# A change to a kernel

A Trainium2 kernel in raw Bass. Each change is traced through the code before it is run; then its result is given, and at the end why.

## The inputs

From the reference program:

~~~python
D_MODEL = 1024
BATCH = 1
SEQ = 256
DEPTH = 2
N_MIXERS = 2
N_CONV_LAYERS = (DEPTH + 1) // 2
N_ATTN_LAYERS = DEPTH // 2
D_FF = 2816
CONV_WIDTH = 31
N_HEADS = 16
HEAD_DIM = D_MODEL // N_HEADS
D_ATTN = N_HEADS * HEAD_DIM
BLOCK_Q = 128
RMS_EPS = 1e-6
LN_EPS = 1e-5
_first_inputs = first_inputs
_narrow_inputs = first_inputs
DEPTH_2 = 1
MLA_HEADS = 8
MLA_NOPE = 128
MLA_ROPE = 64
MLA_V = 128
Q_LORA = 384
KV_LORA = 256
MOBA_HEADS = 8
MOBA_HD = 128
MOBA_BLOCK = 256
MOBA_TOPK = 3
MOBA_QCHUNK = 32
Q_BLOCK = 128
CONV_W = 3
ROPE_THETA = 10000.0
EPS = 1e-6
NEG = -1e30
N_BRANCH = 2
OFF_QLAT = 0
OFF_KVLAT = OFF_QLAT + Q_LORA
OFF_KPE = OFF_KVLAT + KV_LORA
OFF_MOBA = OFF_KPE + MLA_ROPE
OFF_GATE = OFF_MOBA + 3 * MOBA_HEADS * MOBA_HD
IN_COLS = OFF_GATE + N_BRANCH * D_MODEL
F32 = jnp.float32
DEPTH_3 = 1
ATT_HEADS = 8
ATT_HEAD_DIM = 64
ATT_QK_WIDTH = ATT_HEADS * 2 * ATT_HEAD_DIM
ATT_V_WIDTH = ATT_HEADS * 2 * ATT_HEAD_DIM
SSD_EXPAND = 2
SSD_HEAD_DIM = 64
def setup_inputs(seed=0):
    out = dict(first_inputs(seed))
    for name, value in second_inputs(seed + 1).items():
        if name != "x":
            out[name + "_2"] = value
    for name, value in third_inputs(seed + 2).items():
        if name != "x":
            out[name + "_3"] = value
    return out
def setup_inputs(seed=0):
    import zlib
    import numpy as np
    out = dict(_drawn_inputs(seed))
    spreads = {}
    factors = {'attn_norm_2': 8.0,
     'b_gate_2': 8.0,
     'q_norm_2': 8.0,
     'w_uq_2': 8.0,
     'kv_norm_2': 8.0,
     'w_o_mla_2': 2.685,
     'w_o_moba_2': 2.929,
     'ffn_norm_2': 8.0,
     'conv_b_2': 8.0,
     'conv_b_3': 3.359,
     'ssd_norm_w_3': 3.728,
     'lambda_q1_3': 3.079,
     'lambda_k1_3': 3.336,
     'lambda_q2_3': 3.204,
     'lambda_k2_3': 5.418,
     'subln_w_3': 8.0,
     'norm_ffn_w_3': 2.777,
     'b_group_router_3': 5.216,
     'b_expert_router_3': 8.0,
     'final_norm_w_3': 2.75}
    for name, (base, spread) in spreads.items():
        noise = np.random.default_rng([zlib.crc32(name.encode()), seed]).standard_normal(out[name].shape)
        drawn = base * np.exp(spread * noise) if base else spread * noise
        out[name] = jnp.asarray(drawn.astype(out[name].dtype))
    for name, factor in factors.items():
        out[name] = (out[name] * factor).astype(out[name].dtype)
    return out
~~~

## The kernel

This version passes the check below. Parts that the changes do not touch are left out, as marked.

~~~python
from contextlib import ExitStack
import numpy as np
import concourse.bass as bass
from concourse import mybir
P = 128
T = 2
S = T * P
DM = 1024
KC = DM // P
FF = 2816
FC = FF // P
NSLOT = 4
# ... lines 13 to 17 left out
SLOTS = 64
NBLK = NEXP + 2 * S // SLOTS
# ... lines 20 to 23 left out
def constant_columns():
# ... lines 25 to 39 left out
    return {
# ... lines 41 to 46 left out
        "iota": np.tile(np.arange(2 * S, dtype=np.float32), (P, 1)), "row": r[:, None], "slot": (r % SLOTS)[:, None],
# ... lines 48 to 86 left out
class Chain:
# ... lines 88 to 108 left out
    def enter(self, i, own, others):
        self.loop = (i, {self.sem.name: own, **{sem.name: n for sem, n in others}}, {})
# ... lines 111 to 134 left out
        self.wk = sb("wk", [P, 9216])
        self.ss = sb("ss", [P, 16])
        self.bank = ps("bank", [P, 8, 512])
        self.w_loaded = [self.sem(f"w_loaded{i}") for i in range(NSLOT)]
        self.w_used = self.sem("w_used")
# ... lines 140 to 174 left out
class Stage:
# ... lines 176 to 180 left out
    up = None
# ... lines 182 to 206 left out
    def freed(self, j, i=0):
        return i * NSLOT + self.u0 + j + 1
# ... lines 209 to 220 left out
class Setup(Stage):
# ... lines 222 to 250 left out
    def dve(self, dve, chain):
# ... lines 252 to 256 left out
        self.then.up.late = 1
        self.then.up.ahead(dve, chain)
        for n, (a, b) in enumerate((("final_g", "attn_norm_2"), ("final_norm_2", "norm_mix_w_3"))):
# ... lines 260 to 271 left out
class Norm(Stage):
# ... lines 273 to 315 left out
    def dve(self, dve, chain):
        k, nc = self.k, self.k.nc
        self.gather(dve, chain, 3)
        if self.up:
            self.up.take_turns(dve, chain)
# ... lines 321 to 402 left out
        for bank, of in ((5, self.fsq(0)), (4, self.sq(0))):
# ... lines 404 to 516 left out
class GatedUp(Stage):
# ... lines 518 to 530 left out
    def sp(self, sp):
        for j in range(self.UNITS):
# ... lines 533 to 535 left out
            sp.wait_ge(self.k.w_used, self.freed(j))
# ... lines 537 to 565 left out
    def act(self, act, chain):
        k, nc = self.k, self.k.nc
        for n in range(FC):
            act.wait_ge(self.scaled, self.at(self.scaled, n + 1))
            gate = self.t(n)[:, 0, :]
            nc.scalar.activation(gate, gate, ACT.Silu).then_inc(self.gate_ready, 1)
# ... lines 572 to 585 left out
class SevenUp(GatedUp):
# ... lines 587 to 596 left out
    def quarter(self, j, half, up):
        return self.k.slot(self.slot_of(j), 0, KC, 512)[:, 4 * half:4 * half + 4, up * 256:(up + 1) * 256]
# ... lines 599 to 663 left out
    def act(self, act, chain):
# ... lines 665 to 669 left out
        for n in range(FC):
# ... lines 671 to 673 left out
            gate = self.t(n)[:, 0, :]
            nc.scalar.activation(gate, gate, ACT.Silu).then_inc(self.gate_ready, 1)
# ... lines 676 to 719 left out
class ConvUp(GatedUp):
# ... lines 721 to 736 left out
    def gate(self, n):
# ... lines 738 to 741 left out
    def act(self, act, chain):
        k, nc = self.k, self.k.nc
        for n in range(FC):
# ... lines 745 to 747 left out
            nc.scalar.activation(self.gate(n), self.acc(n, 0), ACT.Silu).then_inc(self.gate_ready, 1)
    def dve(self, dve, chain):
        k, nc = self.k, self.k.nc
        norm = self.norm
        def unit(n):
            dve.wait_ge(self.gate_ready, n + 1)
            nc.vector.tensor_tensor(k.big[:, n, :], self.acc(n, 1), self.gate(n), ALU.mult).then_inc(self.hid_done, 1)
# ... lines 755 to 774 left out
class Project(Stage):
# ... lines 776 to 786 left out
    def sp(self, sp):
        for j in range(self.UNITS):
            n = min(4, self.chunks - 4 * j)
            sp.wait_ge(self.k.w_used, self.freed(j))
# ... lines 791 to 825 left out
    def dve(self, dve, chain):
# ... lines 827 to 832 left out
        if self.then.up:
            dve.wait_ge(k.w_used, self.used(0))
            self.then.up.ahead(dve, chain)
# ... lines 836 to 843 left out
class SevenDown(Project):
# ... lines 845 to 858 left out
    def sp(self, sp):
        for j in range(self.UNITS):
            n = self.n(j)
            sp.wait_ge(self.k.w_used, self.freed(j))
# ... lines 863 to 940 left out
    def dve(self, dve, chain):
# ... lines 942 to 948 left out
        if self.then.up:
            self.then.up.late = 1
            dve.wait_ge(k.w_used, self.used(self.UNITS - 3))
            self.then.up.ahead(dve, chain)
# ... lines 953 to 974 left out
class ConvModule(Stage):
# ... lines 976 to 1018 left out
    def sp(self, sp):
        w = self.k.arg["conv_w_pw1"][0]
        for j in range(4):
            parts = [(self.k.slot(self.slot_of(j), 0, KC, 512)[:, :, h * 256:(h + 1) * 256],
                               rows_of(w, h * DM + j * 256, 256)) for h in range(2)]
            sp.wait_ge(self.k.w_used, self.freed(j))
# ... lines 1025 to 1049 left out
        for c, taps, bank in ((6, range(self.TAPS), 4), (7, range(self.TAPS), 5),
                              (5, range(self.TAPS - self.SHARED, self.TAPS), 6)):
# ... lines 1052 to 1071 left out
    def act(self, act, chain):
# ... lines 1073 to 1108 left out
        chain(nc.scalar.activation(k.ss[:, 0:1], k.c("ones")[:, 0:1], ACT.Silu))
        for c in range(KC):
            act.wait_ge(self.scaled, c // 2 + 1)
            nc.scalar.activation(k.big[:, c, :], k.big[:, c, :], ACT.Silu,
# ... lines 1113 to 1166 left out
class Heads(Stage):
# ... lines 1168 to 1178 left out
    def sp(self, sp):
        for g in range(self.G):
# ... lines 1181 to 1183 left out
            sp.wait_ge(self.k.w_used, self.freed(g))
# ... lines 1185 to 1188 left out
    def project_qk(self, pe, g, bank=0):
# ... lines 1190 to 1513 left out
class Attentions(Stage):
# ... lines 1515 to 1521 left out
    def pe(self, pe):
# ... lines 1523 to 1532 left out
        for n, (part, g) in enumerate(self.heads):
# ... lines 1534 to 1544 left out
    def act(self, act, chain):
# ... lines 1546 to 1549 left out
        for n, (part, g) in enumerate(self.heads):
# ... lines 1551 to 1557 left out
    def dve(self, dve, chain):
# ... lines 1559 to 1563 left out
        for n, (part, g) in enumerate(self.heads):
# ... lines 1565 to 1571 left out
class Latent(Stage):
# ... lines 1573 to 1588 left out
    def sp(self, sp):
        w = self.k.arg["w_in_2"][0]
        parts = [(self.k.slot(self.slot_of(0), 0, KC, 512), rows_of(w, 0, 512))]
        sp.wait_ge(self.k.w_used, self.freed(0))
# ... lines 1593 to 1595 left out
        sp.wait_ge(self.k.w_used, self.freed(1))
# ... lines 1597 to 1674 left out
class Mla(Softmax):
# ... lines 1676 to 1687 left out
    def sp(self, sp):
        for j in range(self.UNITS):
# ... lines 1690 to 1695 left out
            sp.wait_ge(self.k.w_used, self.freed(j))
# ... lines 1697 to 1722 left out
        bank = self.qk_bank(g)
# ... lines 1724 to 1769 left out
class Merge(Stage):
# ... lines 1771 to 1800 left out
    def sp(self, sp):
        for j, (c, u) in enumerate(self.order):
            parts = [(self.view(j, n, src.shape[1]), rows_of(w, col, P)) for n, (_, src, w, col) in enumerate(self.parts(c)[u])]
            sp.wait_ge(self.k.w_used, self.freed(j))
# ... lines 1805 to 1814 left out
    def gate(self, pe, n):
        pe.wait_ge(self.loaded(0), self.loads(0))
        self.part(0, 0, n)
    def gates(self, pe):
        for n in range(2):
            self.gate(pe, n)
# ... lines 1821 to 1868 left out
    def act(self, act, chain):
        k, nc = self.k, self.k.nc
        for c in range(KC):
# ... lines 1872 to 1879 left out
            for h in range(2):
                kw = {"bias": k.p(self.bias, h * KC + c)} if self.bias else {}
                gate = k.wk[:, 2048 + (2 * (c % 2) + h) * S:2048 + (2 * (c % 2) + h + 1) * S]
# ... lines 1883 to 1886 left out
                nc.scalar.activation(gate, src, ACT.Sigmoid, **kw).then_inc(self.gate_ready, 1)
# ... lines 1888 to 1920 left out
class Angles(Stage):
# ... lines 1922 to 1943 left out
    def dve(self, dve, chain):
# ... lines 1945 to 1948 left out
        for n, (a, b) in enumerate((("lambda_q1_3", "lambda_k1_3"), ("lambda_q2_3", "lambda_k2_3"))):
# ... lines 1950 to 2043 left out
class StepSizes(Stage):
# ... lines 2045 to 2060 left out
    def sp(self, sp):
        parts = [(self.k.slot(self.slot_of(0), 0, KC, 32), rows_of(self.k.arg["w_in_3"][0], 9216, 32))]
        sp.wait_ge(self.k.w_used, self.freed(0))
# ... lines 2064 to 2097 left out
        chain(nc.scalar.activation(self.scratch(128, 64), self.scratch(64, 64), ACT.Exp, scale=-1.0))
        chain(nc.scalar.activation(self.scratch(128, 64), self.scratch(128, 64), ACT.Ln, bias=1.0), self.log_ready)
# ... lines 2100 to 2121 left out
class Ssd(Stage):
    G, R, D = 8, 4, 64
# ... lines 2124 to 2158 left out
    def sp(self, sp):
        w = self.k.arg["w_in_3"][0]
        for g in range(self.G):
# ... lines 2162 to 2165 left out
            sp.wait_ge(self.k.w_used, self.freed(2 * g))
# ... lines 2167 to 2169 left out
            sp.wait_ge(self.k.w_used, self.freed(2 * g + 1))
# ... lines 2171 to 2247 left out
    def act(self, act, chain):
# ... lines 2249 to 2257 left out
        def silu_z(g):
# ... lines 2259 to 2261 left out
            nc.scalar.activation(self.w4(self.ZS, 512), k.bank[:, 2, :], ACT.Silu).then_inc(self.z_silu, 1)
        def silu_x(g):
# ... lines 2264 to 2266 left out
            nc.scalar.activation(self.w4(self.SV, 1024), self.w4(self.CV, 1024), ACT.Silu).then_inc(self.conv_silu, 1)
# ... lines 2268 to 2391 left out
class Route(Stage):
# ... lines 2393 to 2407 left out
    def sp(self, sp):
# ... lines 2409 to 2411 left out
        sp.wait_ge(self.k.w_used, self.freed(0))
# ... lines 2413 to 2430 left out
        last = nc.tensor.matmul(k.bank[:, 6, 64:128], k.c("ones"), k.oh[:, 2, 0, :], start=False, stop=True, skip_group_check=True)
# ... lines 2432 to 2454 left out
    def dve(self, dve, chain):
        k, nc = self.k, self.k.nc
        v = nc.vector
        sm, wk = k.small, k.wk
# ... lines 2459 to 2484 left out
        ge = wk[:, 300:316].rearrange("p (t n) -> p t n", t=T)
        tt(ge, gl, bc(cols(4, 2), 8), ALU.subtract)
        chain(v.tensor_scalar(gscr, gsel, -1.0, 1e30, ALU.add, ALU.mult))
        for t in range(T):
            e4 = el[:, t, :].rearrange("p (g e) -> p g e", g=8)
            tt(e4, e4, gscr[:, t, :].rearrange("p (g e) -> p g e", e=1).to_broadcast([P, 8, 8]), ALU.add)
        scr = wk[:, 400:528].rearrange("p (t n) -> p t n", t=T)
        first_max(el, 64, cols(6, 2), k.oh[:, 0, :, :], scr)
        chain(v.scalar_tensor_tensor(el, k.oh[:, 0, :, :], -3e30, el, ALU.mult, ALU.add))
        first_max(el, 64, cols(8, 2), k.oh[:, 1, :, :], scr)
        tt(k.oh[:, 2, :, :], k.oh[:, 0, :, :], k.oh[:, 1, :, :], ALU.add, self.oh_ready)
        tt(cols(20, 2), cols(8, 2), cols(6, 2), ALU.subtract, self.exp_in)
        dve.wait_ge(self.rank_ready, 1)
        cnt = k.bank[:, 7, 0:64]
        nb, end, big = wk[:, 600:664], wk[:, 664:728], wk[:, 728:792]
        zero = wk[:, 928:992]
        chain.mark(v.memset(zero, 0.0))
        chain(v.tensor_scalar(nb, cnt, 0.5, None, ALU.is_gt))
        for n in range(1, S // SLOTS):
            chain(v.scalar_tensor_tensor(nb, cnt, n * SLOTS + 0.5, nb, ALU.is_gt, ALU.add))
        chain(v.tensor_tensor_scan(end, nb, zero, 0.0, ALU.add, ALU.add))
        chain(v.tensor_scalar(big, end, k.c("row"), None, ALU.is_le))
        chain(v.tensor_reduce(cols(1, 1), big, AX, ALU.add))
        chain(v.tensor_scalar(cols(0, 1), cols(1, 1), float(NEXP - 1), None, ALU.min), self.list_ready)
        chain(v.tensor_copy(k.rounds[0:1, 0:1], end[0:1, NEXP - 1:NEXP]))
        dve.wait_ge(self.row_ready, 1)
        chain(v.tensor_copy(k.eid[0:1, :], k.bank[0:1, 4, P:2 * P]), self.eid_ready)
        def every(row):
            return row.rearrange("p (t n) -> p t n", t=1).to_broadcast([P, T, NEXP])
        rank = k.bank[:, 6, 0:128].rearrange("p (t n) -> p t n", t=T)
        slots = wk[:, 800:928].rearrange("p (t n) -> p t n", t=T)
        ranks = k.drow[:, 0:128].rearrange("p (t n) -> p t n", t=T)
        tokens, counts = wk[:, 528:592], k.drow[:, 128:192]
        chain.mark(v.tensor_copy(ranks, rank))
        chain(v.tensor_copy(counts, cnt))
        chain(v.tensor_tensor_scan(tokens, counts, zero, 0.0, ALU.add, ALU.add))
        tt(tokens, tokens, counts, ALU.subtract)
        tt(slots, every(tokens), ranks, ALU.add)
        for c in range(2):
            tt(scr, slots, k.oh[:, c, :, :], ALU.mult)
            chain(v.tensor_reduce(k.pslot[:, 2 * c:2 * c + 2], scr, AX, ALU.add))
        self.experts.select(chain)
        first = wk[:, 400:464]
        tt(first, big, counts, ALU.mult)
        chain(v.tensor_reduce(cols(2, 1), first, AX, ALU.add))
        tt(first, big, end, ALU.mult)
        chain(v.tensor_reduce(cols(3, 1), first, AX, ALU.max))
        tt(cols(3, 1), k.c("row"), cols(3, 1), ALU.subtract)
        chain(v.scalar_tensor_tensor(cols(2, 1), cols(3, 1), float(SLOTS), cols(2, 1), ALU.mult, ALU.add), self.list_ready)
        tt(nb, end, nb, ALU.subtract)
        chain(v.scalar_tensor_tensor(slots, every(nb), float(SLOTS), ranks, ALU.mult, ALU.add))
        for c in range(2):
            tt(scr, slots, k.oh[:, c, :, :], ALU.mult)
            chain(v.tensor_reduce(k.dest[:, 2 * c:2 * c + 2], scr, AX, ALU.add))
        dve.wait_ge(self.exp_out, 1)
        chain(v.tensor_reduce(cols(10, 2), ge, AX, ALU.add))
        chain(v.tensor_scalar(cols(12, 2), cols(20, 2), 1.0, None, ALU.add))
        tt(cols(12, 2), cols(12, 2), cols(10, 2), ALU.mult)
        chain(v.reciprocal(k.wgt[:, 0:2], cols(12, 2)))
        tt(k.wgt[:, 2:4], k.wgt[:, 0:2], cols(20, 2), ALU.mult, self.dest_ready)
        dve.wait_ge(self.row_ready, 2)
        chain(v.tensor_copy(k.first[0:1, :], k.bank[0:1, 4, 2 * P:3 * P]), self.eid_ready)
class Experts(Stage):
    PIECES = 3
    fence = False
    def name_sems(self, sem):
        self.sel_ready = sem("sel_ready")
        self.xs_made = sem("xs_made")
        self.xs_taken = sem("xs_taken")
        self.xg_ready = sem("xg_ready")
        self.silu_ready = sem("silu_ready")
        self.hid_ready = sem("hid_ready")
        self.ht_ready = sem("ht_ready")
        self.ht_taken = sem("ht_taken")
        self.y_taken = sem("y_taken")
        self.gw_ready = sem("gw_ready")
        self.put_done = sem("put_done")
        self.x_summed = sem("x_summed")
        self.tail_chain = sem("tail_chain")
    def blocks(self, eng):
# ... lines 2565 to 2571 stand in the diff
    def arrived(self, eng, n, i):
        sem, count = self.landing(n)
        eng.wait_ge(sem, i * 16 + (count + 16))
    def landing(self, n):
        return self.k.w_loaded[n], (self.u0 - n + NSLOT - 1) // NSLOT * UNIT_INC
    def freed(self, i, n):
        return i * self.PIECES + (self.u0 + NSLOT + n)
    def w(self, base, n):
        return self.k.wk[:, base:base + n]
    def piece(self, n):
        return self.k.ring[:, n, :]
    def sorted_rows(self):
        return self.w(self.XS, KC * self.WIDE).rearrange("p (c n) -> p c n", c=KC)
    def window(self):
        return self.w(self.XG, KC * SLOTS).rearrange("p (c n) -> p c n", c=KC)
    def sp(self, sp):
        k = self.k
        sp.wait_ge(self.route.eid_ready, 1)
        with sp.Fori(0, self.blocks(sp)) as i:
            e = sp.value_load(k.eid[0:1, bass.ds(i, 1)], min_val=0, max_val=NEXP - 1)
            gate, up, down = (k.arg[name][0][bass.ds(e, 1), :, :].rearrange("e (p a) n -> p (e a n)", p=P)
                              for name in ("w_expert_gate_3", "w_expert_up_3", "w_expert_down_3"))
            for n, w in enumerate((gate, up, down)):
                sp.wait_ge(k.w_used, self.freed(i, n + 1 - self.PIECES))
                sp.dma_start(self.piece(n), w).then_inc(self.landing(n)[0], 16)
    def clear(self, pe):
        k, nc = self.k, self.k.nc
        pe.wait_ge(self.route.norm.xn_ready, 2)
        pe.wait_ge(self.y_taken, 1)
        pe.wait_ge(self.gw_ready, 1)
        for n in range(4):
            nc.tensor.matmul(k.bank[:, n, :], self.w(self.GW, P), self.w(self.Y, 512), start=True, stop=True,
                             skip_group_check=True)
    def gather(self, pe):
        k, nc = self.k, self.k.nc
        pe.wait_ge(self.route.norm.xn_ready, 1)
        pe.wait_ge(self.sel_ready, 1)
        for c in range(KC):
            if c >= 3:
                pe.wait_ge(self.xs_taken, c - 2)
            for t in range(T):
                last = nc.tensor.matmul(k.bank[:, 5 + c % 3, :], k.xn[:, t, c * P:(c + 1) * P], self.w(self.G + t * 512, 512),
                                        start=t == 0, stop=t == 1)
            last.then_inc(self.xs_made, 1)
    def take_sorted(self, act):
        k, nc = self.k, self.k.nc
        for c in range(KC):
            act.wait_ge(self.xs_made, c + 1)
            nc.scalar.activation(self.sorted_rows()[:, c, 0:2 * S], k.bank[:, 5 + c % 3, :], ACT.Copy,
                                 scale=k.p("norm_ffn_w_3 by row", c)).then_inc(self.xs_taken, 1)
    def put(self, pe, final=False):
        k, nc = self.k, self.k.nc
        gw, y = self.w(self.GW, S), self.w(self.Y, 512)
        for n in range(4):
            r = slice((n % 2) * SLOTS, (n % 2 + 1) * SLOTS)
            last = nc.tensor.matmul(k.bank[:, n, :], gw[r, (n // 2) * P:(n // 2 + 1) * P], y[r, :], start=False, stop=True,
                                    skip_group_check=True)
            if final:
                last.then_inc(self.put_done, 1)
        if not final:
            last.then_inc(self.put_done, 1)
    def pe(self, pe):
        k, nc = self.k, self.k.nc
        ident = k.c("ident")
        xg, hid, ht = self.w(self.XG, KC * SLOTS), self.w(self.HI, 256), self.w(self.HT, 256)
        pe.wait_ge(self.route.rows_taken, 2)
        pe.wait_ge(self.route.eid_ready, 2)
# ... lines 2639 to 2651 stand in the diff
            pe.wait_ge(self.sel_ready, 1)
            pe.wait_ge(self.hid_ready, i + 1)
            for c in range(4):
                r = slice((c // 2) * SLOTS, (c // 2 + 1) * SLOTS)
                last = nc.tensor.transpose(k.bank[:, self.TURN[c // 2], (c % 2) * SLOTS:(c % 2 + 1) * SLOTS], hid[r, (c % 2) * P:(c % 2 + 1) * P],
                                           ident[r, r])
            last.then_inc(self.ht_ready, 1)
            pe.wait_ge(self.ht_taken, i + 1)
            self.arrived(pe, 2, i)
            for c in range(4):
                for m in range(2):
                    a = c * DM + m * 512
                    last = nc.tensor.matmul(k.bank[m * SLOTS:(m + 1) * SLOTS, self.DOWN, :], ht[:, c * SLOTS:(c + 1) * SLOTS],
                                            self.piece(2)[:, a:a + 512], start=c == 0, stop=c == 3)
            last.then_inc(k.w_used, 1)
        pe.wait_ge(self.y_taken, n + 1)
        pe.wait_ge(self.gw_ready, n + 1)
        self.put(pe, final=True)
    def act(self, act, chain):
        k, nc = self.k, self.k.nc
        nc.scalar.activation(self.window(), self.sorted_rows()[:, :, 0:SLOTS], ACT.Copy).then_inc(self.xg_ready, 1)
# ... lines 2673 to 2680 stand in the diff
            act.wait_ge(k.w_used, self.freed(i, 3))
            nc.scalar.activation(self.w(self.Y, 512), k.bank[:, self.DOWN, :], ACT.Copy).then_inc(self.y_taken, 1)
    def empty(self, chain):
        chain(self.k.nc.vector.memset(self.w(self.Y, 512), 0.0), self.y_taken)
        chain(self.k.nc.vector.memset(self.w(self.GW, S), 0.0), self.gw_ready)
    def select(self, chain):
        k, v = self.k, self.k.nc.vector
        chain.mark(v.memset(self.sorted_rows()[:, :, 2 * S:], 0.0))
        for t in range(T):
            g = self.w(self.G + t * 512, 512)
            chain(v.tensor_scalar(g, k.c("iota"), k.pslot[:, t:t + 1], None, ALU.is_equal))
            chain(v.scalar_tensor_tensor(g, k.c("iota"), k.pslot[:, 2 + t:3 + t], g, ALU.is_equal, ALU.add),
                  self.sel_ready if t else None)
    def dve(self, dve, chain):
        k, nc = self.k, self.k.nc
        v = nc.vector
        part, gw, tm = k.pslot[:, 4:5], self.w(self.GW, S), self.w(self.TM, S)
        def quarter(n):
            x = k.x[:, n // 2, (n % 2) * 512:(n % 2 + 1) * 512]
            return v.tensor_tensor(x, k.bank[:, n, :], x, ALU.add)
        chain(v.tensor_copy(part, k.c("slot")))
# ... lines 2702 to 2714 stand in the diff
            chain(v.tensor_scalar(part, part, float(SLOTS), None, ALU.add))
            chain(v.tensor_tensor(gw, gw, tm, ALU.add), self.gw_ready)
        chain.leave(n)
        for j in range(4):
            dve.wait_ge(self.put_done, n + (j + 1))
            quarter(j).then_inc(self.x_summed, 1)
            if j == 2:
                chain.sem = self.tail_chain
                self.final.variance(dve, chain, 0)
def first_block(k):
    a, big, plan = k.arg, k.big, []
    def ffn(i, n, g):
        norm = Norm(k, f"n{i}{n}", ("norm_g", g * KC))
        up = norm.up = SevenUp(k, f"up{i}{n}", norm, a["ffn_w_in"][i, n])
        beside = [Angles(k, "ang")] if g == 0 else []
        up.down = SevenDown(k, f"dn{i}{n}", big, a["ffn_w_out"][i, n], 0.5, up)
        return [norm, up] + beside + [up.down]
    for i in range(2):
        plan += ffn(i, 0, 3 * i)
        norm = Norm(k, f"n{i}b", ("norm_g", (3 * i + 1) * KC), scaled=i == 0, column=i == 1)
        plan += [norm]
        if i == 0:
            conv = ConvModule(k, "conv", norm)
            plan += [conv, Project(k, "pw2", big, KC, a["conv_w_pw2"][0], 1.0, "conv_b_pw2", by=conv)]
        else:
            stick = Stick(k, "stick", norm, k.hR, a["attn_w_qkv"][0], 0, DM, 2 * DM)
            stick.behind = Project(k, "swo", big, KC, a["attn_w_o"][0], banks=(0, 7, 4, 5), begun=True)
            plan += [stick, stick.behind]
        plan += ffn(i, 1, 3 * i + 2)
    return plan
def merged(k):
    return k.wk[:, 0:KC * S].rearrange("p (c n) -> p c n", c=KC)
def second_block(k):
    a, big, mt = k.arg, k.big, merged(k)
    w_in = a["w_in_2"][0]
    norm = FinalThenNorm(k, "n2a", "final_g", 0)
    lat = Latent(k, "lat", norm)
    moba = Roped(k, "moba", norm, k.hT, w_in, 704, 1728, 2752, 1, 128.0 ** -0.5, 64, k.c("cos128"), k.c("sin128"), 8)
    mla = Mla(k, "mla", lat)
    merge = Merge(k, "mrg2", big[:, 0:8, :], a["w_o_mla_2"][0], big[:, 8:16, :], a["w_o_moba_2"][0], w_in, 3776, 4800, "b_gate_2",
                  mla)
    plan = [norm, lat, moba, mla, Attentions(k, "att2", [moba, mla], (lambda pe: merge.gate(pe, 0), lambda pe: merge.gate(pe, 1)), lat.scale, lat), merge,
            Project(k, "out2", mt, KC, a["w_out_2"][0], by=merge, banks=(0, 4, 1, 5))]
    norm = Norm(k, "n2b", ("ffn_norm_2", 0))
    up = ConvUp(k, "cup", norm, a["w_up_2"][0])
    up.down = SevenDown(k, "dn2", big, a["w_down_2"][0], 1.0, up)
    return plan + [norm, up, up.down]
def third_block(k):
    a, big, mt = k.arg, k.big, merged(k)
    w_in = a["w_in_3"][0]
    cos, sin = k.ang[:, 0:S], k.ang[:, S:2 * S]
    norm = FinalThenNorm(k, "n3a", "final_norm_2", KC, column=True)
    diff = Roped(k, "diff", norm, k.hR, w_in, 0, DM, 2 * DM, 2, 0.125, 32, cos, sin, 16)
    sub, dt = SubNorm(k, "sub", diff), StepSizes(k, "dt", norm)
    ssd = Ssd(k, "ssd", sub, dt)
    merge = Merge(k, "mrg3", big[:, 16:24, :], a["w_branch_attn_3"][0], big[:, 0:16, :], a["w_branch_ssd_3"][0], w_in, 9248, 10272, None)
    ssd.merge = merge
    plan = [norm, ScaledAngles(k, "ang", norm), diff, dt, Attentions(k, "att3", [diff], (lambda pe: None, dt.project), norm.finish), sub, ssd, merge,
            Project(k, "out3", mt, KC, a["w_out_3"][0], by=merge, banks=(0, 4, 1, 5)),
            TokenNorm(k, "n3b", ("norm_ffn_w_3", 0))]
    route = plan[-1].route = Route(k, "route", plan[-1])
    experts = route.experts = Experts(k, "moe", route)
    experts.final = FinalNorm(k, "f3", "final_norm_w_3", experts)
    return plan + [route, experts, experts.final]
def stages(k):
    return [Setup(k, "setup")] + first_block(k) + second_block(k) + third_block(k)
def build(nc, arg, only=None):
    with ExitStack() as ctx:
        k = Core(nc, ctx, arg)
        k.pos = k.sb("pos", [P, S], I32)
        k.ang = k.sb("ang", [P, 2 * S])
        k.sd = k.sb("sd", [P, 8, 32])
        k.oh = k.sb("oh", [P, 3, T, NEXP])
        k.dest, k.wgt = k.sb("dest", [P, 4]), k.sb("wgt", [P, 4])
        k.drow, k.wrow = k.sb("drow", [P, 2 * S]), k.sb("wrow", [P, 2 * S])
        k.eid, k.rounds, k.first = k.sb("eid", [P, P], I32), k.sb("rounds", [P, 2], I32), k.sb("first", [P, P], I32)
        k.small, k.pslot = k.sb("small", [P, 40]), k.sb("pslot", [P, 8])
        plan = (only or stages)(k)
        for stage, norm in zip(plan, plan[1:]):
            if isinstance(norm, Norm):
                stage.then = norm
        block = ctx.enter_context(nc.Block())
        def run(eng, kind, chain=None):
# ... lines 2798 to 2830 left out
def kernel(**inputs):
# ... lines 2832 to 2835 left out
    arg = {n: nc.dram_tensor("in_" + n, a.shape, mybir.dt.from_np(a.dtype), kind="ExternalInput").ap()
           for n, a in arrays.items()}
    arg["out"] = nc.dram_tensor("out", (1, S, DM), F32, kind="ExternalOutput").ap()
    arg["decay_rows"] = nc.dram_tensor("decay_rows", (32, S), F32, kind="Internal").ap()
# ... lines 2840 to 2842 left out
~~~

## The check

Each version is built for the chip and then run in the instruction-level simulator with its race detector on. The run must end, and the outputs must be finite and agree with the reference within bounds. A version can fail by a data race, a semaphore race, a deadlock, NaN or inf, wrong values, a read of memory that it has not written, or a refusal by the build. The simulator fills memory that was never written with NaN and refuses most reads of bytes that still belong to an earlier tile. The race detector takes semaphore waits and drains, with what follows from them, as order. Queue order serves between TensorE's matmuls and transposes, except in the row-tile case below; on another engine it does not order a compute instruction's write after an earlier compute instruction's read, whatever the distance. It also counts as data races, when nothing orders them, two engines on one PSUM bank and 32-partition quadrant, reads included; two matmuls from different row tiles of one tiling mode into one bank and quadrant; and two Pool instructions in which different Q7 cores both read or both write the same 16 partitions, the cores being counted from each operand's start partition. A wait on an engine's compute instruction covers its earlier compute instructions. Most reads of SBUF or PSUM bytes last written under another tensor's name are refused, padding included.

## Change 1, to the kernel above

~~~diff
--- before.py
+++ after.py
@@ -2565,7 +2565,7 @@
         return eng.value_load(self.k.rounds[0:1, 0:1], min_val=1, max_val=NBLK)
     WIDE = 2 * S + SLOTS
     XS, XG, Y, SI, HI, HT, GW, TM, G = 1024, 5632, 6144, 6656, 7168, 7424, 7680, 7936, 8192
-    GU, TURN, DOWN = 7, (4, 6), 5
+    GATE, UP, TURN, DOWN = 7, 4, (4, 6), 5
     def __init__(self, k, name, route):
         super().__init__(k, name)
         self.route = route
@@ -2639,13 +2639,14 @@
         n = self.blocks(pe)
         with pe.Fori(0, n) as i:
             pe.wait_ge(self.xg_ready, i + 1)
-            for m in range(2):
-                self.arrived(pe, m, i)
-            for c in range(KC):
-                for m in range(2):
-                    last = nc.tensor.matmul(k.bank[m * SLOTS:(m + 1) * SLOTS, self.GU, :], xg[:, c * SLOTS:(c + 1) * SLOTS],
-                                            self.piece(m)[:, c * 512:(c + 1) * 512], start=c == 0, stop=c == KC - 1)
-            last.then_inc(k.w_used, 2)
+            for j, bank in enumerate((self.GATE, self.UP)):
+                self.arrived(pe, j, i)
+                for c in range(KC):
+                    w = self.piece(j)[:, c * 512:(c + 1) * 512].rearrange("k (p a) -> k a p", a=4)
+                    for m in range(2):
+                        last = nc.tensor.matmul(k.bank[m * SLOTS:(m + 1) * SLOTS, bank, 0:256], xg[:, c * SLOTS:(c + 1) * SLOTS],
+                                                w[:, 2 * m:2 * m + 2, :], start=c == 0, stop=c == KC - 1)
+                last.then_inc(k.w_used, 1)
             pe.wait_ge(self.y_taken, i + 1)
             pe.wait_ge(self.gw_ready, i + 1)
             self.put(pe)
@@ -2673,8 +2674,9 @@
         act.wait_ge(self.route.eid_ready, 2)
         with act.Fori(0, self.blocks(act)) as i:
             first = act.value_load(k.first[0:1, bass.ds(i + 1, 1)], min_val=0, max_val=2 * S)
+            act.wait_ge(k.w_used, self.freed(i, 1))
+            nc.scalar.activation(self.w(self.SI, 256), k.bank[:, self.GATE, 0:256], ACT.Silu).then_inc(self.silu_ready, 1)
             act.wait_ge(k.w_used, self.freed(i, 2))
-            nc.scalar.activation(self.w(self.SI, 512)[SLOTS:P, :], k.bank[0:SLOTS, self.GU, :], ACT.Silu).then_inc(self.silu_ready, 1)
             nc.scalar.activation(self.window(), self.sorted_rows()[:, :, bass.ds(first, SLOTS)], ACT.Copy).then_inc(self.xg_ready, 1)
             act.wait_ge(self.ht_ready, i + 1)
             nc.scalar.activation(pair(self.w(self.HT, 256)), k.bank[:, self.TURN[0]:self.TURN[1] + 1:2, 0:P], ACT.Copy).then_inc(self.ht_taken, 1)
@@ -2702,13 +2704,10 @@
         dve.wait_ge(self.route.rows_taken, 2)
         n = self.blocks(dve)
         with dve.Fori(0, n) as i:
-            chain.enter(i, 4, [(self.hid_ready, 1), (self.gw_ready, 1)])
+            chain.enter(i, 3, [(self.hid_ready, 1), (self.gw_ready, 1)])
             dve.wait_ge(self.silu_ready, i + 1)
-            gate, up = (ap.rearrange("q (p a) -> q p a", a=4) for ap in (self.w(self.SI, 512)[SLOTS:P, :], k.bank[SLOTS:P, self.GU, :]))
-            for h in range(2):
-                by_row = self.w(self.HI, 256)[h * SLOTS:(h + 1) * SLOTS, :].rearrange("q (a p) -> q p a", a=2)
-                last = v.tensor_tensor(by_row, up[:, :, 2 * h:2 * h + 2], gate[:, :, 2 * h:2 * h + 2], ALU.mult)
-                chain(last, self.hid_ready if h else None)
+            dve.wait_ge(k.w_used, self.freed(i, 2))
+            chain(v.tensor_tensor(self.w(self.HI, 256), k.bank[:, self.UP, 0:256], self.w(self.SI, 256), ALU.mult), self.hid_ready)
             dve.wait_ge(self.put_done, i + 1)
             chain(v.scalar_tensor_tensor(gw, k.drow[:, 0:S], part, k.wrow[:, 0:S], ALU.is_equal, ALU.mult))
             chain(v.scalar_tensor_tensor(tm, k.drow[:, S:2 * S], part, k.wrow[:, S:2 * S], ALU.is_equal, ALU.mult))
~~~

### Trace

1. The hunks, in order.
- Constants: `GU = 7` becomes `GATE, UP = 7, 4`. `TURN = (4, 6)` and `DOWN = 5` stay, so bank 4 now has two uses.
- PE: gate goes to bank 7 and up to bank 4, columns 0:256, with the weights read through a permuted view. `w_used` rises by 1 twice instead of by 2 once, and piece 1's arrival is awaited later.
- ACT: a new wait `freed(i, 1)`. Silu now covers 128 partitions by 256 columns of `SI`. The window copy stays behind `freed(i, 2)`.
- DVE: two half products become one [128, 256] product. There is a new wait `freed(i, 2)`, and the own count drops from 4 to 3.

2. Do the values land in the same places? The old code had f = 4p + a along 512 columns and put `HI[h*64 + q, a'*128 + p]` from a = 2h + a'. The new view `"k (p a) -> k a p"` has shape [128, 4, 128] with element steps 1 and 4. `w[:, 2 * m:2 * m + 2, :]` then streams 256 elements, a' outer and p inner, into partitions m*64 onward. For m = 1, output column 130 is a' = 1, p = 2, a = 3, so f = 11. The old form put that element at HI row 64 + q, column 130 as well. Gate and up use the same order, so the product matches element by element, and the transposes of `hid[r, ...]` see the old layout.

3. Operand legality. The moving view takes its partitions from dim 0 alone, and its later steps stay within one 512-column run. The output is 64 partitions by 256 fp32, which is 1 KiB and fits in one bank. The free counts are 2*128 = 256 on both sides. How the builder treats a three-dimensional moving operand against a two-dimensional output is not printed; nothing shown forbids it. The DVE product reads one PSUM tensor and one SBUF tensor, both from partition 0, which respects the Trainium skill's PSUM page on at most one PSUM tensor input.

4. Accumulation flags. Do the two m groups, open together in one bank, clear each other? `start=c == 0` for m = 0 covers partitions 0-63 (quadrants 0, 1), and for m = 1 partitions 64-127 (quadrants 2, 3). The Trainium skill's PSUM page states the clearing per bank and written quadrant, so the groups are independent. Both matmuls use all 128 rows, so they are different column tiles and not different row tiles.

5. The `w_used` counts. `freed(i, n)` is 3i + u0 + NSLOT + n; call the base B.
- Trip 0: gate raises it to B+1, up to B+2, down to B+3. ACT silu waits B+1, DVE waits B+2, the window waits B+2, and the Y copy waits B+3.
- Trip 5: B+16, B+17, B+18.
- Last trip n-1: it ends at B+3n, as before.
- SP reloading gate in trip i+1 waits `freed(i + 1, -2)` = B+3i+1, the gate's last matmul. For up it is B+3i+2, and for down B+3i+3.
PE alone raises the count here, and matmuls complete in program order, so each value has one source.

6. Can the early gate reload confuse an arrival wait? PE waits on `w_loaded[0]` for trip i before the gate matmuls. The next DMA on that slot is released only by their completion, so only one is in flight per semaphore. Piece 1's wait uses `w_loaded[1]`, a separate semaphore.

7. Bank 7 reuse. ACT reads it after B+3i+1. PE writes it again in trip i+1, after `pe.wait_ge(self.hid_ready, i + 1)`. That value comes from DVE after `dve.wait_ge(self.silu_ready, i + 1)`, and so after the ACT read. On the first trip, gather left sorted rows in banks 5 to 7 and ACT's `take_sorted` reads them. PE's `pe.wait_ge(self.xg_ready, i + 1)` is met by an ACT copy from those sorted rows. The call sites are left out, but a wait on that ACT copy covers earlier ACT instructions.

8. Bank 4 is the deliberate overlap: does an up result collide with the transposes? Within a trip, DVE reads `k.bank[:, self.UP, 0:256]` after B+3i+2 and raises `hid_ready` on completion. PE waits `hid_ready >= i + 1` before the transposes into bank 4. The same wait also orders the 64-row transposes after the 128-row up matmuls by semaphore, so queue order is not needed across that change of row tile.

9. From the transposes to the next up. ACT copies banks 4 and 6 after `ht_ready` and raises `ht_taken`. PE waits `pe.wait_ge(self.ht_taken, i + 1)` before down, so trip i+1's up matmuls follow both the transposes' completion and their reader. In the middle of a trip, while DVE reads bank 4, PE can be in `put` on banks 0-3 and ACT reads only SBUF or bank 7. No bank is shared at that moment.

10. Bank 4 on the first trip is now written earlier than before. The printed readers are DVE's copies of `k.bank[0:1, 4, P:2 * P]` and `k.bank[0:1, 4, 2 * P:3 * P]`, which raise `eid_ready` to 1 and 2. PE waits `eid_ready, 2` and `rows_taken, 2` ahead of the loop, and these close the printed reads. Any other Route readers of bank 4 would be in omitted lines.

11. SBUF reuse. `SI` at 6656:6912 is rewritten by ACT in trip i+1 after gate i+1, which follows PE's `hid_ready` wait for trip i, so DVE's read is over. The lower 64 partitions are newly used, but ACT writes them before DVE reads them, under the same tensor `wk`. `HI` is rewritten after up i+1, which PE issues after the `ht_taken` wait, so the transposes have finished reading it. The window overwrites `xg` after B+3i+2, when gate and up have both read it; waiting for gate alone would not have sufficed.

12. The DVE chain count. Old chained operations without an outside semaphore were the first half product, gw, tm and part: 4. The new ones are gw, tm and part: 3, which agrees with `chain.enter(i, 3, ...)`. `hid_ready` and `gw_ready` still rise once per trip. Chain's body is left out, but the count follows the form that had 4.

13. Could the waits form a cycle? ACT silu needs gate only, DVE needs silu and up, and neither waits on `put`. PE then takes `y_taken` and `gw_ready` from the previous trip, runs `put`, and waits for `hid_ready`, which DVE gives before its own `put_done` wait. ACT's window copy needs up and precedes its `ht_ready` wait. No cycle appears, and trip n-1 matches trip 0.

14. Weighing: no fault is found. The riskiest new access is up's write to bank 4, shared with the transposes. It is closed by `pe.wait_ge(self.hid_ready, i + 1)` on one side and `pe.wait_ge(self.ht_taken, i + 1)` on the other. What remains is the builder's view of the permuted moving operand and the omitted Route lines. The forecast is a pass.

Verdict before the run: it passes the check (chance of passing: 90 in 100).

### Result

The version passed the check. It also gave the right result on a Trainium2 chip.

## Why change 1 passed

A near version failed with a data race:

~~~text
RaceCondition: Single-core race (core 0)
READ(wk) without proper synchronization with prior op WRITE(wk) which is DVE instruction #2746, but this READ is only synchronized with DVE instructions through #2745.
[cut]
~~~

From that version to this one:

~~~diff
--- before.py
+++ after.py
@@ -2640,8 +2640,8 @@
         with pe.Fori(0, n) as i:
             pe.wait_ge(self.xg_ready, i + 1)
-            for n, bank in enumerate((self.GATE, self.UP)):
-                self.arrived(pe, n, i)
+            for j, bank in enumerate((self.GATE, self.UP)):
+                self.arrived(pe, j, i)
                 for c in range(KC):
-                    w = self.piece(n)[:, c * 512:(c + 1) * 512].rearrange("k (p a) -> k a p", a=4)
+                    w = self.piece(j)[:, c * 512:(c + 1) * 512].rearrange("k (p a) -> k a p", a=4)
                     for m in range(2):
                         last = nc.tensor.matmul(k.bank[m * SLOTS:(m + 1) * SLOTS, bank, 0:256], xg[:, c * SLOTS:(c + 1) * SLOTS],
~~~

The place most easily broken is the name `n` in `Experts.pe`. `n = self.blocks(pe)` holds the trip count and is needed after the loop: `pe.wait_ge(self.y_taken, n + 1)` and `pe.wait_ge(self.gw_ready, n + 1)` guard `self.put(pe, final=True)`. The new loop `for j, bank in enumerate((self.GATE, self.UP))` leaves `n` alone.

The near version wrote `for n, bank in enumerate(...)`. Python then leaves `n` at 1, so both tail waits ask for 2. The `empty` writes give 1 and each trip adds 1, so 2 means only that the first trip has finished. The final `put` can then read `gw` and `Y` before the last trip's writes. The message reports a READ(wk) ordered only through DVE #2745 while the write is #2746: likely a last-trip write of `gw` against a matmul of that `put`. PE's last effective wait on DVE is then `hid_ready`, and the first DVE instruction after that product is `chain(v.scalar_tensor_tensor(gw, ...))`, which fits the two adjacent numbers. It names no PE instruction.

The rule, that a semaphore wait must reach the count of the last write, comes from the check and the code. The kernel before the change had no inner `n` in this method. The renaming is the only difference between the two versions. For this version the chip result is given; no chip result is given for the near version.

The trace in hindsight. Steps 5 and 8 to 9 carried the forecast: their recount gives B+3i+1, B+3i+2 and B+3i+3, and bank 4 is fenced by the `hid_ready` and `ht_taken` waits.

The riskiest point was not examined. Step 13 ends with "trip n-1 matches trip 0", and no step follows `n` to the two waits after the loop or notes that the new loop variable must not be `n`.

Step 7 on `take_sorted`, step 10 on other Route readers of bank 4, and step 12 on Chain's body rested on left-out lines. The pass settles for the simulator step 3's doubt on the three-dimensional moving operand and those open points; the right chip result shows the operand works there.

To carry over. When an edit adds or renames a Python loop variable inside an engine's loop body, check every later use of that name, above all in waits after the loop whose counts come from the trip count.
